# A change to a kernel

A Trainium2 kernel in Tile. Each change is traced through the code before it is run; then its result is given, and at the end why.

## The inputs

From the reference program:

~~~python
D_MODEL = 1024
BATCH = 1
SEQ = 128
DEPTH = 1
DEC_BATCH = 1
DEC_SEQ = 512
PAST_LEN = 128
GRID_W = 64
HA = 4
DKA = 128
DVA = 128
WA = HA * DVA
HB = 8
NB = 64
WB = HB * NB
R_DECAY = 64
R_AAA = 64
R_GATE = 128
RWKV_COLS = 3 * WB + 2 * R_DECAY + 2 * R_AAA + R_GATE
HC = 4
DHC = 128
WC = HC * DHC
D_FF = 2816
HGRN_CHUNK = 32
MLSTM_CHUNK = 64
RMS_EPS = 1e-6
RWKV_LN_EPS = 64e-5
IN_WIDTHS = (HA * DKA, HA * DKA, HA * DKA, WA, WA, RWKV_COLS, WC, WC, WC, WC, 4 * HC, 3 * D_MODEL)
D_IN = 3 * HA * DKA + 2 * WA + RWKV_COLS + 4 * WC + 4 * HC + 3 * D_MODEL
F32 = jnp.float32
kernel_name = 'hybrid_bidir_recurrent_diffusion_step'
~~~

The reference program's inputs, by name, type and shape:

~~~text
x_prompt: float32 [1, 128, 1024]
x_sample: float32 [1, 512, 1024]
state_hgrn: float32 [1, 1, 2, 4, 128, 128]
state_rwkv: float32 [1, 1, 2, 8, 64, 64]
state_mlstm_C: float32 [1, 1, 2, 4, 128, 128]
state_mlstm_n: float32 [1, 1, 2, 4, 128]
state_mlstm_m: float32 [1, 1, 2, 4]
c: float32 [1, 1024]
c_ctx: float32 [1024]
w_ada: float32 [1, 1024, 6144]
b_ada: float32 [1, 6144]
norms: float32 [1, 4, 1024]
w_in: float32 [1, 1024, 9616]
hgrn_lb: float32 [1, 512]
hgrn_norm: float32 [1, 512]
rwkv_mu: float32 [1, 4, 1920]
rwkv_w0: float32 [1, 2, 512]
rwkv_w2: float32 [1, 2, 64, 512]
rwkv_a0: float32 [1, 2, 512]
rwkv_a2: float32 [1, 2, 64, 512]
rwkv_g2: float32 [1, 128, 512]
rwkv_kk: float32 [1, 512]
rwkv_ka: float32 [1, 512]
rwkv_rk: float32 [1, 512]
rwkv_ln: float32 [1, 2, 512]
mlstm_gate_b: float32 [1, 4, 4]
mlstm_norm: float32 [1, 512]
w_branch: float32 [1, 3, 512, 1024]
w_out: float32 [1, 1024, 1024]
w_ffn_in: float32 [1, 1024, 5632]
w_ffn_out: float32 [1, 2816, 1024]
~~~

## The kernel

This version passes the check below. Parts that the changes do not touch are left out, as marked.

~~~python
from contextlib import ExitStack
import numpy as np
import concourse.bass as bass
import concourse.tile as tile
from concourse import mybir
F32 = mybir.dt.float32
F32R = mybir.dt.float32r
F16 = mybir.dt.float16
U8 = mybir.dt.uint8
AF = mybir.ActivationFunctionType
ALU = mybir.AluOpType
# ... lines 12 to 17 stand in the diff
LAG0 = 0
LAG1 = 0
PJ2 = 4
HB = 2
ARB = 2
HSP = ()
PFO = (0, 1, 3, 5)
ADP = (0, 2)
VTB = 1
# ... lines 27 to 40 left out
YBB = 2
# ... lines 42 to 45 left out
KD = 8
C_DECAY = float(np.exp(-0.5))
LN2 = float(np.log(2.0))
HQ, HFF, HFB, HI, HG, RW = 0, 512, 1024, 1536, 2048, 2560
MQ, MK, MV, MO, MG, GT = 4480, 4992, 5504, 6016, 6528, 6544
RB = {"r": 0, "k": 4, "v": 8, "wlo": 12, "alo": 13, "glo": 14}
MIX = []
MIX_AT = {}
def _mix(name, start):
    MIX_AT[name] = len(MIX)
    MIX.append(start)
for _n in ("wlo", "alo", "glo"):
# ... lines 58 to 64 left out
for _h in range(4):
    for _n, _o in (("mq", MQ), ("mk", MK), ("mv", MV), ("mo", MO)):
        _mix(f"{_n}{_h}", _o + 128 * _h)
for _b in range(3):
    for _m in range(8):
        _mix(f"g{_b}_{_m}", GT + 1024 * _b + 128 * _m)
# ... lines 71 to 80 left out
for _n, _w in (("ident", 128), ("strict", 64), ("incl", 64), ("strict_b", 64),
# ... lines 82 to 87 left out
def _consts():
    c = np.zeros((128, NCC), np.float32)
    p = np.arange(128)[:, None]
    j = np.arange(128)[None, :]
# ... lines 92 to 95 left out
    s, t = p % 64, np.arange(64)[None, :]
    put("strict", (s < t) * 1.0)
    put("incl", (s <= t) * 1.0)
# ... lines 99 to 103 left out
    cols = np.zeros((128, 8))
# ... lines 105 to 110 left out
    tt = np.arange(T)[None, :] + 0 * p
    r = np.concatenate([(tt % 64 != 0), (s == t), (tt % 128 != 0)], axis=1)
    m = np.zeros((128, NMK))
# ... lines 114 to 122 left out
    p, j = p % 32, np.arange(32)[None, :]
    for i, h in enumerate((8, 4, 2, 1)):
        m[:, o + i * 32:o + (i + 1) * 32] = (p // (2 * h) == j // (2 * h)) & (p // h != j // h)
    m[:, o + 4 * 32:] = p == j
    return np.concatenate([c, m, r], axis=1).astype(np.float32)
def _blocks(w, starts, width=128):
    K = w.shape[0] // 128
    out = np.zeros((len(starts), 128, K, width), np.float32)
    for i, s in enumerate(starts):
        out[i] = w[:, s:s + width].reshape(K, 128, width).transpose(1, 0, 2)
    return out.reshape(len(starts), 128, K * width)
def _cols(a):
    return np.ascontiguousarray(a).reshape(-1, 128).T
def layout(i):
    g = {k: np.asarray(v) for k, v in i.items()}
    out = {}
    x = np.concatenate([g["x_sample"][0], g["x_prompt"][0]], axis=0)
    out["xT"] = x.T.reshape(KD, 128, T).transpose(1, 0, 2)
    out["cT"] = np.stack([g["c"][0], g["c_ctx"]], axis=1).reshape(KD, 128, 2).transpose(1, 0, 2)
    w_ada = g["w_ada"][0]
    out["wada"] = np.concatenate(
# ... lines 144 to 146 left out
    w_in = g["w_in"][0].copy()
    w_in[:, RW + 1536:RW + 1792] = w_in[:, [RW + j for j in mixed]]
    mu = g["rwkv_mu"].copy()
    mu[..., 1536:1792] = mu[..., mixed]
    wmix = _blocks(w_in, [max(s, 0) for s in MIX])
    mg = np.zeros((1024, 128), np.float32)
# ... lines 153 to 156 left out
    out["wbr"] = np.stack([g["w_branch"][0, b].reshape(4, 128, 4, 2, 128).transpose(2, 1, 3, 0, 4).reshape(4, 128, 1024)
# ... lines 158 to 164 left out
    pc = np.zeros((128, NPC), np.float32)
# ... lines 166 to 174 left out
    put("rk", _cols(g["rwkv_rk"]))
    put("ln", _cols(g["rwkv_ln"]))
    put("lb", _cols(g["hgrn_lb"]))
    put("hn", _cols(g["hgrn_norm"]))
    put("mn", _cols(g["mlstm_norm"]))
    for q in range(4):
        pc[32 * q:32 * q + 4, PC["gb"]] = g["mlstm_gate_b"][0, q]
    for d in range(2):
# ... lines 183 to 188 stand in the diff
    cn = np.zeros((128, 8, 129), np.float32)
    cn[:, :, :128] = g["state_mlstm_C"][0, 0].reshape(8, 128, 128).transpose(1, 0, 2)
    cn[:, :, 128] = g["state_mlstm_n"][0, 0].reshape(8, 128).T
    out["scn"] = cn
    out["cst"] = _consts()
    return {k: np.ascontiguousarray(v) for k, v in out.items()}
_INS = ["xT", "cT", "wada", "wmix", "wbr", "wout", "wff1", "wff2", "pcol", "wlr", "shg", "srw", "scn",
        "cst"]
_OUTS = [("yT", (128, KD, T)), ("ohg", (128, 8, 128)), ("orw", (128, 4, 2, 64)), ("ocn", (128, 8, 129)),
         ("om", (2, 4, 1))]
def unlayout(r):
# ... lines 200 to 206 left out
    return tuple(np.ascontiguousarray(a) for a in (y[None, TL:], y[None, :TL], hg, rw, c, n, m))
def build(tc, **A):
    nc = tc.nc
    dve, act, pe, pool, sp = nc.vector, nc.scalar, nc.tensor, nc.gpsimd, nc.sync
    X = ExitStack()
    def tt(out, a, b, op):
        dve.tensor_tensor(out, a, b, op)
    def mul(out, a, b):
        tt(out, a, b, ALU.mult)
    def stt(out, a, s, b, op0, op1):
        dve.scalar_tensor_tensor(out, a, s, b, op0, op1)
    def ts(out, a, s1, s2=None, op0=ALU.mult, op1=ALU.add):
# ... lines 219 to 222 left out
    def mm(out, lhsT, rhs, start=True, stop=True):
        pe.matmul(out, lhsT=lhsT, rhs=rhs, start=start, stop=stop)
    def f32(ap):
        return ap.bitcast(F32)
    with ExitStack() as top:
        cp = top.enter_context(tc.tile_pool(name="const", bufs=1))
        ps = top.enter_context(tc.tile_pool(name="ps", bufs=2, space=PSUM))
        pj_x = ExitStack()
        def pj_pool(bufs):
            pj_x.close()
            return pj_x.enter_context(tc.tile_pool(name="pj", bufs=bufs, space=PSUM))
# ... lines 234 to 239 left out
        sp.dma_start(cT, A["cT"])
        sp.dma_start(pcol, A["pcol"])
        act.dma_start(cols, A["cst"][:, CC["cols"]:CC["cols"] + 8])
        def C(n, w=128):
            return cst[:, CC[n]:CC[n] + w]
# ... lines 245 to 248 left out
        def run(g):
            for _ in g:
# ... lines 251 to 253 left out
        def wload(src, n=1024, pool_=None):
            raw = (raw_p if pool_ is None else pool_).tile([128, 1024], F32, name="raw")
            sp.dma_start(raw[:, :n], src)
            return raw
        def wsplit(src, n=1024, pool_=None, keep=None, raw=None):
            raw = raw or wload(src, n, pool_)
            out = []
            for o in range(0, n, 512):
# ... lines 262 to 264 left out
                act.copy(hi[:, :w], raw[:, o:o + w])
# ... lines 266 to 268 left out
                else:
                    tt(lo[:, :w], raw[:, o:o + w], f32(hi[:, :w]), ALU.subtract)
# ... lines 271 to 274 left out
        def half_proj(wts, x, KB, n, evac, acc=None, ks=None):
            acc = acc or pj_p[0].tile([128, HN], F32, name="pj")
            for k in ks or range(KB):
                hi, lo, o = wts[k]
                for i, (a, b) in enumerate(passes((hi, lo), x)):
                    bk = b[k] if isinstance(b, list) else b[:, k]
                    mm(acc, a[:, o:o + 128], half(bk, n), k == 0 and i == 0, k == KB - 1 and i == 2)
# ... lines 282 to 298 left out
        def whole(g):
            n = sum(1 for _ in g)
            for _ in range(n):
                yield
        def half(t, n):
            return t[:, n * HN:(n + 1) * HN]
        def to_sb(t, scale=1.0):
            def f(acc, n):
                act.activation(half(t, n), acc, AF.Copy, scale=scale)
# ... lines 308 to 314 left out
        def ada_part(acc, raw, k0, w):
            for a in range(1024 // w):
                k = k0 + a
                q = slice(32 * (k % 4), 32 * (k % 4) + 32)
                mm(acc[q], sc32[:, k], raw[:, a * w:a * w + w], k < 4, k >= 4)
        def ada_columns(o, rows, n):
            col_ = pj_p[0].tile([128, 4, 2], F32, name="col_", tag="pj")
            for m in range(n):
                mm(col_[:, m], rows[:, m * 128:m * 128 + 128], cols[:, COL_SEL:COL_SEL + 2])
            tt(mod[:, o:o + n], col_[:, :n], P("b_ada", o, n).unsqueeze(2).to_broadcast([128, n, 2]), ALU.add)
        def ada_first(pool_, rows_p):
            last = None
            for b in range(4):
                acc = pj_p[0].tile([128, 512], F32, name="acc", tag="pj")
# ... lines 329 to 331 left out
                act.copy(rows, acc)
# ... lines 333 to 343 left out
        def modcols(i_norm, j_scale, a, k0=0, n=4):
            stt(a[:, k0:k0 + n], mod[:, j_scale * 8 + k0:j_scale * 8 + k0 + n], 1.0,
                P("norms", i_norm * 8 + k0, n).unsqueeze(2).to_broadcast([128, n, 2]), ALU.add, ALU.mult)
        RANGES = ((0, TL, 0), (TL, T, 1))
        def sq_add(S, b, pool_, first, r=slice(0, T)):
            if first:
                act.activation(S[:, r], b, AF.Square)
            else:
                sq = pool_.tile([128, r.stop - r.start], F32, name="sq", bufs=2)
                act.activation(sq, b, AF.Square)
                tt(S[:, r], S[:, r], sq, ALU.add)
# ... lines 355 to 362 left out
            S = pool_.tile([128, T], F32, name="S")
# ... lines 364 to 394 left out
        with tc.tile_pool(name="st0", bufs=1) as s0, tc.tile_pool(name="rawa", bufs=ADAB) as rawa:
            xT = s0.tile([128, KD, T], F32, name="xT")
            for k in range(0, KD, 2):
                sp.dma_start(xT[:, k:k + 2], A["xT"][:, k:k + 2])
            rstd = rms_rstd([xT[:, k] for k in range(KD)], s0, 1024.0)
            for k in range(KD):
                mul(xT[:, k], xT[:, k], rstd)
            raws = ada_first(rawa, s0)
            ones2 = s0.tile([128, 128], F32, name="ones2")
            sp.dma_start(ones2, A["cst"][:, CC["bones"]:CC["bones"] + 128])
            stage = s0.tile([128, NMK + T + 64], F32, name="stage")
            sp.dma_start(cst, A["cst"][:, :CC["caus"]])
            sp.dma_start(stage, A["cst"][:, NCC:NCC + NMK + T + 64])
# ... lines 408 to 414 left out
            act.copy(bones, ones2)
# ... lines 416 to 430 left out
        def by_token(dst, src, ps, tag="A"):
            for c0, n in CP:
                tr = ps.tile([128, 4, 128], F32, name="btr", tag=tag)
                for i in range(n):
                    pe.transpose(tr[:, i], src[:, (c0 + i) * 128:(c0 + i + 1) * 128], ident)
                act.copy(dst[:, c0:c0 + n, 0:128], tr[:, :n])
# ... lines 437 to 439 left out
        def fill():
            def to_dram(i, name, raw=False):
                def ev(acc, n):
                    gs = gt_p.tile([128, HN], F32, name="gs")
                    if raw:
                        act.copy(gs, acc)
                    else:
                        act.activation(gs, acc, AF.Tanh, scale=0.5)
                    sp.dma_start(half(gates[i], n), gs)
                yield from whole(mixproj(name, h, ev))
                filled.add(i)
            def ada_units():
                last = None
                for u in range(16):
                    acc = pj_p[0].tile([128, 256], F32, name="acc", tag="pj")
# ... lines 455 to 459 left out
                    act.copy(rows[:, :256], acc)
# ... lines 461 to 465 left out
            todo = {"g": [(b * 8 + m, f"g{b}_{m}") for b in range(3) for m in range(8)],
# ... lines 467 to 477 left out
        at = [0]
# ... lines 479 to 489 left out
        def run_over(main, under, rate):
            a = 0.0
            for _ in main:
# ... lines 493 to 499 left out
        with ExitStack() as rs:
            HE = pool if 0 else dve
            pj_p[0] = pj_pool(2)
            ps1 = rs.enter_context(tc.tile_pool(name="ps1", bufs=1, space=PSUM))
            lw = rs.enter_context(tc.tile_pool(name="lw", bufs=1))
            rk_p = rs.enter_context(tc.tile_pool(name="rkv", bufs=1))
            tp = rs.enter_context(tc.tile_pool(name="rtmp", bufs=2))
            dp = rs.enter_context(tc.tile_pool(name="rdir", bufs=1))
            gp = rs.enter_context(tc.tile_pool(name="rgrp", bufs=2))
# ... lines 509 to 515 left out
            tt(cc[:, 1], P("mu", 0, 15), P("mu", 15, 15), ALU.add)
            tt(cc[:, 0], P("mu", 30, 15), P("mu", 45, 15), ALU.add)
            tt(cc[:, 0], cc[:, 0], cc[:, 1], ALU.add)
            ts(cc, cc, -1.0, 1.0)
            E = [lw.tile([128, 2, 4, 64], F16, name=f"E{l}") for l in range(6)]
            for e_ in E:
                pool.tensor_copy(e_.rearrange("p d c t -> p (d c) t"), i2h.unsqueeze(1).to_broadcast([128, 8, 64]))
            N16 = lw.tile([128, 2, 4, 2, 64], F16, name="N16")
            pool.memset(N16, 0.0)
            minv = msk[:, 0:12 * 64].rearrange("p (d l t) -> p d l t", d=2, l=6)
            def shifted(name, j, out):
# ... lines 527 to 534 left out
                stt(o3[:, :, 1:], r3[:, :, :63], mu(0), o3[:, :, 1:], ALU.mult, ALU.add)
                stt(o3[:, :, :63], r3[:, :, 1:], mu(1), o3[:, :, :63], ALU.mult, ALU.add)
                c = TL + 64
                stt(out[:, c:c + 1], raw[:, c - 1:c], mu(0), out[:, c:c + 1], ALU.mult, ALU.add)
                stt(out[:, c - 1:c], raw[:, c:c + 1], mu(1), out[:, c - 1:c], ALU.mult, ALU.add)
                stt(out[:, 64:TL], raw[:, :TL - 64], mu(2), out[:, 64:TL], ALU.mult, ALU.add)
                stt(out[:, :TL - 64], raw[:, 64:TL], mu(3), out[:, :TL - 64], ALU.mult, ALU.add)
                yield
            lo_ = [lw.tile([128, T], F32, name=f"lo{d}") for d in range(2)]
            glo = lw.tile([128, T], F32, name="glo_t")
            for d in range(2):
                run(shifted(("wlo", "alo")[d], 12 + d, lo_[d]))
                act.activation(lo_[d][0:64], lo_[d][0:64], AF.Tanh)
            run(shifted("glo", 14, glo))
            act.activation(glo, glo, AF.Tanh, scale=0.5)
            ts(glo, glo, 0.5, 0.5)
            HS = ((0, 64), (64, 128))
# ... lines 552 to 555 left out
            D2 = range(2)
            def rwkv_pair(p, R):
                r, k, nkk, VT, wl = [R[x] for x in ("r", "k", "nkk", "VT", "wl")]
                Pe, PL, iP, ta = [None] * 2, [None] * 2, [None] * 2, [None] * 2
                done = [{} for _ in range(3)]
                def elem():
                    for d in D2:
                        tw = dp.tile([128, T], F32, name=f"tw{d}")
# ... lines 564 to 572 stand in the diff
                        dve.tensor_tensor_scan(tw[:, ::st], r64, tw[:, ::st], 0.0, ALU.mult, ALU.add)
                        yield
                        Pe[d] = dp.tile([128, 10, 65], F32, name=f"Pe{d}")
                        edge, last = (0, 64) if d == 0 else (64, 0)
                        pool.memset(Pe[d][:, :, edge:edge + 1], 1.0)
                        act.activation(Pe[d][:, :, CUR[d]], v4(tw), AF.Exp, scale=-0.5 * C_DECAY)
                        act.activation(tw, tw, AF.Exp, scale=0.5 * C_DECAY)
                        PL[d] = dp.tile([128, 10], F32, name=f"PL{d}", bufs=2)
                        pool.tensor_copy(PL[d], Pe[d][:, :, last])
                        iP[d], ta[d] = v4(tw), v4(ta_)
# ... lines 583 to 590 stand in the diff
                    mul(AX[:, :n, 1], v4(r)[:, cs], Pe[d][:, cs, CUR[d]])
                    mul(m2, m2, v4(k)[:, cs])
                    yield
                    for e, (s0_, s1_) in enumerate(HS):
                        q0, q1 = HS[1 - e]
                        stt(BK[s0_:s1_, :n, e], m1[s0_:s1_], -0.5, iP[d][s0_:s1_, cs], ALU.mult, ALU.mult)
                        mul(BK[s0_:s1_, :n, 1 - e], m2[s0_:s1_], iP[d][s0_:s1_, cs])
                        pool.tensor_copy(SV[q0:q1, d, :n, e], VT[q0:q1, cs])
                    yield
                def prepare(gi):
                    g = done[gi]
# ... lines 602 to 608 stand in the diff
                    for d in D2:
                        AX.append(gp.tile([128, 4, 2, 64], F32, name=f"AX{d}"))
# ... lines 611 to 640 stand in the diff
                        for d in D2:
                            for i in range(n):
                                for e, (s0_, s1_) in enumerate(HS):
                                    f(d, i, e, slice(s0_, s1_))
                    Y = E[0]
                    for e, (s0_, s1_) in enumerate(HS):
                        act.copy(N16[s0_:s1_, :, :n, e], NA[s0_:s1_, :, e, :n])
                        dve.copy_predicated(Y[s0_:s1_, :, :n], mki(0, s0_, s1_), NA[s0_:s1_, :, e, :n])
# ... lines 649 to 671 stand in the diff
                    act.copy(Xf[:, :, :n], xp[:, :, :n])
# ... lines 673 to 725 stand in the diff
                            for d in D2:
                                c = c0[d] + ii[d]
# ... lines 728 to 742 stand in the diff
                    if gi == 0:
                        act.copy(dst[:, 0:8], oc.rearrange("p d i t -> p (d i) t"))
                    elif gi == 1:
                        for d in D2:
                            tt(dst[:, c0[d]:c0[d] + n], dst[:, c0[d]:c0[d] + n], oc[:, d], ALU.add)
                    else:
                        act.copy(dst[:, 8:10], oc[:, 0, :2])
                        tt(dst[:, 8:10], dst[:, 8:10], oc[:, 1, :2], ALU.add)
                    yield
                return elem, prepare, scan
            def head_sum(b, eng):
                hi = tp.tile([128, HN], F32R, name="s_hi", bufs=1)
                lo = tp.tile([128, HN], F32R, name="s_lo", bufs=1)
                act.copy(hi, b)
                eng.tensor_tensor(lo, b, f32(hi), ALU.subtract)
                acc = ps.tile([128, HN], F32, name="hs", tag="A")
                mm(acc, bones, hi, True, False)
                mm(acc, bones, lo, False, True)
                return acc
# ... lines 762 to 772 stand in the diff
                nkk = rk_p.tile([128, T], F32, name="nkk", bufs=RB2)
                t1 = tp.tile([128, T], F32, name="t")
                act.activation(t1, k, AF.Square, scale=P("kk", p))
                for n in range(2):
                    ts(half(nkk, n), head_sum(half(t1, n), HE), 1e-24, op0=ALU.max)
                act.activation(nkk, nkk, AF.Ln, scale=float(2 ** 18))
                act.activation(nkk, nkk, AF.Exp, scale=-0.5, bias=col(COL_9LN2))
                stt(nkk, k, P("kk", p), nkk, ALU.mult, ALU.mult)
                ts(nkk, nkk, -1.0)
                VT = rk_p.tile([128, 10, 64], F32, name="VT", bufs=VTB)
                dve.tensor_copy(vx[:, T:], vx[:, :64])
                for a in range(2):
                    for b0 in (0, 4):
                        nb = min(4, 5 - b0)
                        tr = ps.tile([128, 4, 128], F32, name="vtr", tag="A")
                        for i in range(nb):
                            o = (b0 + i) * 128 + 64 * a
                            pe.transpose(tr[:, i], vx[:, o:o + 128], ident)
                        lo_c, hi_c = 2 * b0 + a, (2 * b0 + 1 + a) % 10
                        act.copy(VT[0:64, lo_c:lo_c + 2 * nb - 1:2], tr[0:64, :nb, 64:128])
                        dve.tensor_copy(VT[64:128, hi_c:hi_c + 2 * nb - 1:2], tr[64:128, :nb, 0:64])
                yb = rk_p.tile([128, T], F32, name="yb", bufs=YBB)
                t2 = tp.tile([128, T], F32, name="t")
                stt(t2, r, P("rk", p), k, ALU.mult, ALU.mult)
                for n in range(2):
# ... lines 798 to 804 stand in the diff
                t3 = tp.tile([128, T], F32, name="t")
                act.activation(t3, cen, AF.Square)
                rs_ = tp.tile([128, T], F32, name="t")
                for n in range(2):
                    act.activation(half(rs_, n), head_sum(half(t3, n), dve), AF.Ln, scale=1.0 / 64, bias=col(COL_EPS64))
                act.activation(rs_, rs_, AF.Exp, scale=-0.5)
                stt(cen, cen, P("ln", p), rs_, ALU.mult, ALU.mult)
# ... lines 812 to 818 stand in the diff
            def fronts():
                for p in range(4):
                    yield from rwkv_front(p, Rs[p])
            fr = fronts()
            def front_ahead():
                for x in fr:
                    yield
                    while at[0] < 3 and Rs[at[0] + 1].get("ready"):
                        yield
            def chain(*gens):
# ... lines 829 to 835 stand in the diff
                for p in range(4):
                    while not Rs[p].get("ready"):
                        yield next(fr)
                    at[0] = p
                    elem, prepare, scan = rwkv_pair(p, Rs[p])
                    for gi in range(3):
                        g = chain(elem(), prepare(0)) if gi == 0 else prepare(gi)
                        yield from weave((last, SRATE[p]), (g, 1.0)) if last else g
                        last = scan(gi)
                        if gi == 2:
# ... lines 846 to 848 left out
        with ExitStack() as ms, ExitStack() as mr:
            y2 = ExitStack()
            y_p = y2.enter_context(tc.tile_pool(name="yac", bufs=1, side="right", reuse_waits="tile"))
            ya = y_p.tile([128, 2, 4, T], F32R, name="ya")
            yc = y_p.tile([128, 4, T], F32, name="yc")
            def y_split(y, hd, t):
                act.copy(y[:, 0, hd], t)
                tt(y[:, 1, hd], t, f32(y[:, 0, hd]), ALU.subtract)
# ... lines 857 to 859 left out
            ps2 = ms.enter_context(tc.tile_pool(name="ps2", bufs=HB, space=PSUM, reuse_waits="tile"))
# ... lines 861 to 863 left out
            sp.dma_start(r128, A["cst"][:, NCC + NMK + T + 64:])
            sp.dma_start(caus, A["cst"][:, CC["caus"]:CC["cols"]].rearrange("p (a b) -> p a b", b=128))
# ... lines 866 to 868 left out
            tt(lb[:, 0], P("lb", 0, 4), P("lb", 0, 4), ALU.subtract)
            act.activation(lb[:, 0], lb[:, 0], AF.Exp)
            dve.reciprocal(lb[:, 1], lb[:, 0])
            mul(lb[:, 1], lb[:, 0], lb[:, 1])
            tt(lb[:, 1], lb[:, 1], lb[:, 1], ALU.subtract)
# ... lines 874 to 878 left out
            def hgrn_head(hd):
# ... lines 880 to 887 left out
                b, kd, qe, SSs, zs, ls, khs, ebs = [], [], [], [], [], [], [], []
                D2 = range(2)
                for d in D2:
                    z = ht.tile([128, T], F32, name="hT1")
                    yield from mixproj(f"hf{'fb'[d]}{hd}", h, to_sb(z))
                    zs.append(z)
                for d in D2:
                    l = ht.tile([128, T], F32, name="hT2")
                    act.activation(l, zs[d], AF.Abs)
                    act.activation(l, l, AF.Exp, scale=-1.0)
                    ls.append(l)
# ... lines 899 to 901 left out
                for d in D2:
# ... lines 903 to 905 left out
                    stt(kk_, zs[d], 0.0, l, ALU.max, ALU.add)
                    act.activation(kk_, kk_, AF.Exp, scale=-1.0)
                    stt(l, zs[d], 0.0, l, ALU.min, ALU.subtract)
                    st = 1 if d == 0 else -1
                    dve.tensor_tensor_scan(bb[:, ::st], r128, l[:, ::st], 0.0, ALU.mult, ALU.add)
                    b.append(bb)
                    kd.append(kk_)
                    yield
                for d in D2:
                    end = 127 if d == 0 else 0
                    kh = ht.tile([128, T], F32, name="hT1")
                    tt(c5(kh), c5(b[d])[:, :, end:end + 1].to_broadcast([128, 5, 128]), c5(b[d]), ALU.subtract)
                    act.activation(kh, kh, AF.Exp)
                    mul(kh, kh, kd[d])
# ... lines 920 to 923 left out
                    mul(q_, q_, q)
                    khs.append(kh)
                    qe.append(q_)
                    ebs.append(eb)
                    yield
                for d in D2:
                    S = hb.tile([128, 4, 128], F32, name=f"hS{d}")
                    sp.dma_start(S[:, 0 if d == 0 else 3], A["shg"][:, d * 4 + hd])
                    cs = (0, 1, 2, 4) if d == 0 else (3, 2, 1, 4)
                    tr = ps2.tile([128, 4, 128], F32, name="htr", tag="H")
                    for i, c in enumerate(cs):
                        pe.transpose(tr[:, i], khs[d][:, c * 128:(c + 1) * 128], ident)
                    kt = ht.tile([128, 4, 128], F32, name="hkt", bufs=1)
                    act.copy(kt, tr)
                    pr = ps2.tile([128, 4, 128], F32, name="hpr", tag="H")
                    for i, c in enumerate(cs):
                        mm(pr[:, i], kt[:, i], v[:, c])
                    for i, c in enumerate(cs[:3]):
                        cn = c + 1 if d == 0 else c - 1
                        stt(S[:, cn], S[:, c], ebs[d][:, c:c + 1], pr[:, i], ALU.mult, ALU.add)
                    fs = ht.tile([128, 128], F32, name="hfs")
                    act.copy(fs, pr[:, 3])
                    sp.dma_start(A["ohg"][:, d * 4 + hd], fs)
                    SSs.append(S)
# ... lines 948 to 950 left out
                def level(T1, T2, hh):
                    w = max(hh, 32)
                    g = ps2.tile([128, 5, w], F32, name="hg_", tag="H")
                    for c in range(5):
                        for b in range(128 // w):
                            o, t = c * 128 + b * w, c * 128 + (b ^ (hh >= 32)) * w
                            mm(g[b * w:(b + 1) * w, c], T1[:, o:o + w], T2[:, t:t + w])
                    if hh >= 32:
                        for b in range(128 // w):
                            R, t = slice(b * w, (b + 1) * w), (b ^ 1) * w
                            if b % 2:
                                act.copy(AT[R, :, t:t + w], g[R])
                            else:
                                dve.tensor_copy(AT[R, :, t:t + w], g[R])
                    elif hh == 16:
                        act.copy(AD, g)
                    else:
                        o = 12 * 64 + (8, 4, 2, 1, 0).index(hh) * 32
                        dve.copy_predicated(AD, msk[:, o:o + 32].unsqueeze(1).to_broadcast([128, 5, 32]), g)
                for hh in (64, 32, 16, 8, 4, 2, 1):
                    n = T // (2 * hh)
                    def lr(t):
# ... lines 973 to 976 left out
                    (fl, fr), (bl, br) = lr(b[0]), lr(b[1])
                    (l1, r1), (l2, r2) = lr(T1), lr(T2)
                    fm = fl[:, :, hh - 1:hh].to_broadcast([128, n, hh])
                    bm = br[:, :, 0:1].to_broadcast([128, n, hh])
                    pool.tensor_tensor(l1, fm, fl, ALU.subtract)
                    pool.tensor_tensor(r1, bm, br, ALU.subtract)
                    tt(l2, bl, bm, ALU.subtract)
                    tt(r2, fr, fm, ALU.subtract)
                    act.activation(T1, T1, AF.Exp)
                    act.activation(T2, T2, AF.Exp)
                    mul(l1, l1, lr(kd[0])[0])
                    mul(r1, r1, lr(kd[1])[1])
                    mul(T2, T2, q)
# ... lines 990 to 992 left out
                tt(T1, kd[0], kd[1], ALU.add)
                level(T1, q, 0)
                for b in range(4):
                    R = slice(b * 32, b * 32 + 32)
                    (pool if b in ADP else dve).tensor_copy(AT[R, :, b * 32:b * 32 + 32], AD[R])
# ... lines 998 to 1023 left out
                for c0, n in CP:
                    tr = ps2.tile([128, 4, 128], F32, name="hotr", tag="H")
# ... lines 1026 to 1039 left out
            ROWS = (32, 96)
            def mlstm_gates():
# ... lines 1042 to 1057 left out
                for d in range(2):
                    R = slice(ROWS[d], ROWS[d] + 4)
# ... lines 1060 to 1085 left out
                for d in range(2):
                    R = slice(ROWS[d], ROWS[d] + 4)
# ... lines 1088 to 1094 left out
                for a in range(2):
                    for c0, n in ((0, 4), (4, 1)):
                        tr = ps.tile([128, 4, 128], F32, name="mtr", tag="A")
# ... lines 1098 to 1121 left out
            def mlstm_head(hd, mt):
                k = mt.tile([128, T], F32, name="mk", bufs=1)
# ... lines 1124 to 1126 left out
                k = mt.tile([128, T], F32, name="mk", bufs=1)
# ... lines 1128 to 1132 left out
                for c0, n in CP:
                    s_ = ps.tile([128, 4, 128], F32, name="ms", tag="A")
# ... lines 1135 to 1202 left out
                for c0, n in ((0, 4), (4, 1)):
                    tr = ps.tile([128, 4, 128], F32, name="mhtr", tag="A")
# ... lines 1205 to 1225 left out
        with tc.tile_pool(name="gsig", bufs=2, reuse_waits="tile") as gsig_p:
# ... lines 1227 to 1287 left out
            rows = ps.tile([128, HN], F32, name="rr", tag="A")
# ... lines 1289 to 1306 left out
        with tc.tile_pool(name="op", bufs=1, reuse_waits="tile") as op_:
# ... lines 1308 to 1312 left out
            def load_x(k, n):
                xin.append(op_.tile([128, HN], F32, name="xi", bufs=KD))
# ... lines 1315 to 1317 left out
            def after_out(n):
                r1 = rstd_out(S1, sql, n, op_)
                S2 = op_.tile([128, HN], F32, name="S2", bufs=2)
# ... lines 1321 to 1375 left out
        NA = NAK
# ... lines 1377 to 1380 left out
        for j, wg, wu, u, sg in early[::-1]:
# ... lines 1382 to 1387 left out
        for j in range(EW + 1, 22):
            wg = wsplit(A["wff1"][2 * j + 1])
# ... lines 1390 to 1398 left out
        with tc.tile_pool(name="fo", bufs=1, reuse_waits="tile") as fo:
# ... lines 1400 to 1443 left out
~~~

## The check

Each version is built for the chip and then run in the instruction-level simulator with its race detector on. The run must end, and the outputs must be finite and agree with the reference within bounds. A version can fail by a data race, a semaphore race, a deadlock, NaN or inf, wrong values, a read of memory that it has not written, or a refusal by the build. The simulator fills memory that was never written with NaN and refuses most reads of bytes that still belong to an earlier tile. Tile gives a tile its slot at its first write; tiles of one tag take their slots in the order in which the code first writes them, while other ready work may be reordered; a deadlock over slots is found when the kernel is built. The race detector takes semaphore waits and drains, with what follows from them, as order. Queue order serves between TensorE's matmuls and transposes, except in the row-tile case below; on another engine it does not order a compute instruction's write after an earlier compute instruction's read, whatever the distance. It also counts as data races, when nothing orders them, two engines on one PSUM bank and 32-partition quadrant, reads included; two matmuls from different row tiles of one tiling mode into one bank and quadrant; and two Pool instructions in which different Q7 cores both read or both write the same 16 partitions, the cores being counted from each operand's start partition. A wait on an engine's compute instruction covers its earlier compute instructions. Most reads of SBUF or PSUM bytes last written under another tensor's name are refused, padding included.

## Change 1, to the kernel above

~~~diff
--- before.py
+++ after.py
@@ -12,6 +12,7 @@
 PSUM = bass.MemoryType.PSUM
 T, TL, HN = 640, 512, 320
 BKB = 1
+PB = 3
 MLO = (1,)
 EARLY = ('wlo', 'alo')
 NAK = 10
@@ -183,6 +184,8 @@
         pc[32 + 64 * d:36 + 64 * d, PC["m0"]] = g["state_mlstm_m"][0, 0, d]
     out["pcol"] = pc
     lr = [np.concatenate([g["rwkv_w2"][0, d], g["rwkv_a2"][0, d]]) for d in range(2)] + [g["rwkv_g2"][0]]
+    lr = [np.concatenate([a[64 * e:64 * e + 64] if e == f else np.zeros((64, 512), np.float32) for f in range(2)])
+          for a in lr[:2] for e in range(2)] + lr[2:]
     out["wlr"] = np.stack([a.reshape(128, 4, 128) for a in lr]).transpose(1, 2, 0, 3)
     out["shg"] = g["state_hgrn"][0, 0].reshape(8, 128, 128).transpose(1, 0, 2)
     out["srw"] = g["state_rwkv"][0, 0].reshape(2, 4, 2, 64, 64).transpose(2, 4, 1, 0, 3).reshape(128, 4, 2, 64)
@@ -564,9 +567,8 @@
                         ta_ = dp.tile([128, T], F32, name=f"ta{d}")
                         for n in range(2):
                             for dst, e, i in ((tw, 0, d * 4 + p), (ta_, 1, 8 + d * 4 + p)):
-                                q0, q1 = HS[e]
                                 acc = ps.tile([128, HN], F32, name="lr", tag="A")
-                                mm(acc, wl[q0:q1, d], half(lo_[d][q0:q1], n))
+                                mm(acc, wl[:, 2 * d + e], half(lo_[d], n))
                                 act.activation(half(dst, n), acc, AF.Tanh, scale=0.5, bias=hw0[:, i:i + 1])
                         ts(tw, tw, 1.0, op0=ALU.add)
                         st = 1 if d == 0 else -1
@@ -583,8 +585,8 @@
                         yield
                 def operands(d, c0, n, AX, BK, SV):
                     cs = slice(c0, c0 + n)
-                    m1 = gp.tile([128, 4, 64], F32, name="m1", bufs=1)[:, :n]
-                    m2 = gp.tile([128, 4, 64], F32, name="m2", bufs=1)[:, :n]
+                    m12 = gp.tile([128, 2, 4, 64], F32, name="m12", tag="Df", bufs=1)
+                    m1, m2 = m12[:, 0, :n], m12[:, 1, :n]
                     act.activation(m2, ta[d][:, cs], AF.Identity, scale=hka[:, p:p + 1], bias=omk[:, p:p + 1])
                     stt(m1, ta[d][:, cs], 1.0, v4(nkk)[:, cs], ALU.add, ALU.mult)
                     mul(AX[:, :n, 0], v4(nkk)[:, cs], Pe[d][:, cs, PRV[d]])
@@ -602,7 +604,7 @@
                     n = GROUPS[0][gi][1]
                     c0 = [GROUPS[d][gi][0] for d in D2]
                     SV = gp.tile([128, 2, 4, 2, 64], F32, name="SV")
-                    NA = gp.tile([128, 2, 2, 4, 64], F32, name="NA", bufs=1)
+                    NA = gp.tile([128, 2, 2, 4, 64], F32, name="NA")
                     RR = gp.tile([128, 2, 2, 4, 64], F32, name="RR")
                     AX, BT = [], []
                     cv = None
@@ -611,30 +613,21 @@
                         BK = gp.tile([128, 4, 2, 64], F32, name="BK", bufs=BKB)
                         yield from operands(d, c0[d], n, AX[d], BK, SV)
                         strict, incl = (("strict", "incl"), ("strict_b", "incl_b"))[d]
-                        for e, (s0_, s1_) in enumerate(HS):
-                            p1 = ps1.tile([128, 4, 128], F32, name="p1", tag="B")
-                            for i in range(n):
-                                mm(p1[:, i], BK[s0_:s1_, i].rearrange("p a b -> p (a b)"), AX[d][s0_:s1_, i])
-                            def mk(nm):
-                                return C(nm, 64).unsqueeze(1).to_broadcast([128, n, 64])
-                            mul(NA[:, d, e, :n], p1[:, :n, 0:64], mk(strict))
-                            mul(RR[:, d, e, :n], p1[:, :n, 64:128], mk(incl))
-                            yield
-                        tr = ps1.tile([128, 4, 128], F32, name="tr", tag="B")
+                        def mk(nm):
+                            return C(nm, 64).unsqueeze(1).to_broadcast([128, n, 64])
+                        p1 = [ps1.tile([128, 4, 128], F32, name="p1", tag="B", bufs=PB) for _ in HS]
+                        for i in range(n):
+                            for e, (s0_, s1_) in enumerate(HS):
+                                mm(p1[e][:, i], BK[s0_:s1_, i].rearrange("p a b -> p (a b)"), AX[d][s0_:s1_, i])
+                        tr = ps1.tile([128, 4, 128], F32, name="tr", tag="B", bufs=PB)
                         BT.append(gp.tile([128, 4, 128], F32, name=f"BT{d}"))
                         for i in range(n):
                             pe.transpose(tr[:, i], BK[:, i].rearrange("p a b -> p (a b)"), ident)
+                        for e in range(2):
+                            mul(NA[:, d, e, :n], p1[e][:, :n, 0:64], mk(strict))
+                            mul(RR[:, d, e, :n], p1[e][:, :n, 64:128], mk(incl))
                         act.copy(BT[d][:, :n], tr[:, :n])
                         yield
-                    cv = ps1.tile([128, 2, 4, 64], F32, name="cv", tag="B")
-                    CV = gp.tile([128, 2, 4, 64], F32, name="CV")
-                    for d in D2:
-                        for i in range(n):
-                            for e, (s0_, s1_) in enumerate(HS):
-                                q0, q1 = HS[1 - e]
-                                mm(cv[s0_:s1_, d, i], NA[q0:q1, d, e, i], VT[q0:q1, c0[d] + i])
-                    act.copy(CV[:, :, :n], cv[:, :, :n])
-                    yield
                     def mki(l, a=0, b=128):
                         return minv[a:b, :, l].unsqueeze(2).to_broadcast([b - a, 2, n, 64])
                     def each(f):
@@ -649,23 +642,24 @@
                     X = gp.tile([128, 2, 4, 64], F16, name="X")
                     dve.transpose(X, Y)
                     for l in range(1, 6):
-                        q = ps1.tile([128, 2, 4, 64], F32, name="q", tag="B")
+                        q = ps1.tile([128, 2, 4, 64], F32, name="q", tag="B", bufs=PB)
                         for d in D2:
                             for i in range(n):
                                 mm(q[:, d, i], N16[:, d, i].rearrange("p a b -> p (a b)"), X[:, d, i])
                         dve.copy_predicated(E[l][:, :, :n], mki(l), q[:, :, :n])
                         yield
                         if l < 5:
-                            xt = ps1.tile([128, 2, 4, 64], F32, name="xt", tag="B")
+                            xt = ps1.tile([128, 2, 4, 64], F32, name="xt", tag="B", bufs=PB)
                             each(lambda d, i, e, s_: mm(xt[s_, d, i], Y[s_, d, i], E[l][s_, d, i]))
+                        y2 = ps1.tile([128, 2, 4, 64], F32, name="y2", tag="B", bufs=PB)
+                        each(lambda d, i, e, s_: mm(y2[s_, d, i], E[l][s_, d, i], Y[s_, d, i]))
+                        if l < 5:
                             X = gp.tile([128, 2, 4, 64], F16, name="X")
                             act.copy(X[:, :, :n], xt[:, :, :n])
-                        y2 = ps1.tile([128, 2, 4, 64], F32, name="y2", tag="B")
-                        each(lambda d, i, e, s_: mm(y2[s_, d, i], E[l][s_, d, i], Y[s_, d, i]))
                         Y = gp.tile([128, 2, 4, 64], F16, name="Y")
                         act.copy(Y[:, :, :n], y2[:, :, :n])
                         yield
-                    xp = ps1.tile([128, 2, 4, 64], F32, name="xp", tag="B")
+                    xp = ps1.tile([128, 2, 4, 64], F32, name="xp", tag="B", bufs=PB)
                     each(lambda d, i, e, s_: mm(xp[s_, d, i], Y[s_, d, i], i2h[s_]))
                     Xf = gp.tile([128, 2, 4, 64], F32, name="Xf", bufs=1)
                     Df = gp.tile([128, 2, 4, 64], F32, name="Df", bufs=1)
@@ -673,53 +667,56 @@
                     id2 = C("id2", 64).unsqueeze(1).unsqueeze(1).to_broadcast([128, 2, n, 64])
                     tt(Df[:, :, :n], id2, xp[:, :, :n], ALU.subtract)
                     yield
-                    rr = ps1.tile([128, 2, 4, 64], F32, name="rr", tag="B")
+                    rr = ps1.tile([128, 2, 4, 64], F32, name="rr", tag="B", bufs=PB)
                     each(lambda d, i, e, s_: mm(rr[s_, d, i], NA[s_, d, e, i], Xf[s_, d, i]))
-                    R16 = gp.tile([128, 2, 4, 64], F16, name="R16", bufs=1)
+                    R16 = gp.tile([128, 2, 4, 64], F16, name="R16", tag="X")
                     tt(R16[:, :, :n], Df[:, :, :n], rr[:, :, :n], ALU.add)
                     yield
-                    dy = ps1.tile([128, 2, 4, 64], F32, name="dy", tag="B")
+                    dy = ps1.tile([128, 2, 4, 64], F32, name="dy", tag="B", bufs=PB)
                     each(lambda d, i, e, s_: mm(dy[s_, d, i], R16[s_, d, i], Y[s_, d, i]))
                     Yf = gp.tile([128, 2, 4, 64], F32, name="Yf")
                     tt(Yf[:, :, :n], dy[:, :, :n], Y[:, :, :n], ALU.add)
-                    g.update(AX=AX, SV=SV, RR=RR, BT=BT, Y=Yf, CV=CV, c0=c0, n=n)
+                    g.update(AX=AX, SV=SV, NA=NA, RR=RR, BT=BT, Y=Yf, c0=c0, n=n)
                     yield
                 def scan(gi):
-                    AX, SV, RR, BT, Y, CV, c0, n = [done[gi][x] for x in ("AX", "SV", "RR", "BT", "Y", "CV", "c0", "n")]
+                    AX, SV, NA, RR, BT, Y, c0, n = [done[gi][x] for x in ("AX", "SV", "NA", "RR", "BT", "Y", "c0", "n")]
                     z = ps1.tile([128, 3, 2, 64], F32, name="z")
-                    oc = ps1.tile([128, 2, 4, 64], F32, name="oc")
+                    Ss = done[0]["Sn"] if gi == 1 else gp.tile([128, 4, 2, 64], F32, name="Ss")
+                    if gi == 0:
+                        done[0]["Sn"] = gp.tile([128, 4, 2, 64], F32, name="Ss")
+                    St = [Ss[:, 0]]
                     if gi != 1:
-                        St = gp.tile([128, 2, 64], F32, name="St")
                         if gi == 0:
-                            sp.dma_start(St, A["srw"][:, p])
+                            sp.dma_start(St[0], A["srw"][:, p])
                         else:
-                            pool.memset(St, 0.0)
-                    else:
-                        St = done[0]["St"]
-                    CV8 = CV.rearrange("p d i t -> p (d i) t")
+                            pool.memset(St[0], 0.0)
                     SV8 = SV.rearrange("p d i e t -> p (d i) e t")
                     for j in range(n):
                         ii = (j, n - 1 - j)
                         both = slice(ii[0], 4 + ii[1] + 1, 4 + ii[1] - ii[0])
                         final = gi == 2 and j == n - 1
                         more = j + 1 < n or gi != 1
-                        zs = gp.tile([128, 2, 64], F32, name="zs")
+                        zs = gp.tile([128, 2, 64], F32, name="zs", bufs=1)
+                        for d in D2:
+                            for e, (s0_, s1_) in enumerate(HS):
+                                q0, q1 = HS[1 - e]
+                                mm(z[s0_:s1_, 0, d], NA[q0:q1, d, e, ii[d]], SV[q0:q1, d, ii[d], e], d == 0, False)
                         for d in D2:
                             for s0_, s1_ in HS:
-                                mm(z[s0_:s1_, 0, d], AX[d][s0_:s1_, ii[d], 0], St[s0_:s1_, d])
-                        tt(zs, z[:, 0], CV8[:, both], ALU.add)
+                                mm(z[s0_:s1_, 0, d], AX[d][s0_:s1_, ii[d], 0], St[j][s0_:s1_, d], False, True)
+                        dve.tensor_copy(zs, z[:, 0])
                         if more:
-                            sp_ = gp.tile([128, 2, 64], F32, name="sp_")
+                            sp_ = gp.tile([128, 2, 64], F32, name="sp_", bufs=1)
                             for d in D2:
                                 c = c0[d] + ii[d]
-                                pool.tensor_scalar(sp_[:, d], St[:, d], PL[d][:, c:c + 1], None, ALU.mult)
+                                pool.tensor_scalar(sp_[:, d], St[j][:, d], PL[d][:, c:c + 1], None, ALU.mult)
                         for d in D2:
                             for s0_, s1_ in HS:
                                 mm(z[s0_:s1_, 1, d], Y[s0_:s1_, d, ii[d]], zs[s0_:s1_, d])
                         dve.tensor_copy(SV8[0:64, both, 0], z[0:64, 1])
                         act.copy(SV8[64:128, both, 1], z[64:128, 1])
                         if more:
-                            S2 = gp.tile([128, 2, 64], F32, name="St")
+                            S2 = Ss[:, j + 1] if j < 3 else done[0]["Sn"][:, 0]
                             for d in D2:
                                 for e, (s0_, s1_) in enumerate(HS):
                                     mm(z[s0_:s1_, 2, d], BT[d][:, ii[d], 64 * e:64 * e + 64], SV[:, d, ii[d], e])
@@ -728,15 +725,18 @@
                                 stt(S2[:, d], z[:, 2, d], PL[d][:, c:c + 1], sp_[:, d], ALU.mult, ALU.add)
                             if final:
                                 sp.dma_start(A["orw"][:, p], S2)
-                        for d in D2:
+                            St.append(S2)
+                        yield
+                    oc = ps1.tile([128, 2, 4, 64], F32, name="oc", tag="B", bufs=PB)
+                    for d in D2:
+                        for i in range(n):
+                            for e, (s0_, s1_) in enumerate(HS):
+                                mm(oc[s0_:s1_, d, i], SV[:, d, i, e], RR[:, d, e, i], d == 0 and i == 0, False)
+                    for d in D2:
+                        for i in range(n):
+                            j = i if d == 0 else n - 1 - i
                             for s0_, s1_ in HS:
-                                mm(oc[s0_:s1_, d, ii[d]], St[s0_:s1_, d], AX[d][s0_:s1_, ii[d], 1], True, False)
-                            for e, (s0_, s1_) in enumerate(HS):
-                                mm(oc[s0_:s1_, d, ii[d]], SV[:, d, ii[d], e], RR[:, d, e, ii[d]], False, True)
-                        if more:
-                            St = S2
-                        yield
-                    done[gi]["St"] = St
+                                mm(oc[s0_:s1_, d, i], St[j][s0_:s1_, d], AX[d][s0_:s1_, i, 1], False, True)
                     if gi == 0:
                         R["osum"] = rk_p.tile([128, T], F32, name="osum")
                     dst = v4(R["osum"])
@@ -762,11 +762,13 @@
             def rwkv_front(p, R):
                 r = rk_p.tile([128, T], F32, name="r", bufs=RB2)
                 k = rk_p.tile([128, T], F32, name="k", bufs=RB2)
-                wl = rk_p.tile([128, 3, 128], F32, name="wl", bufs=2)
-                sp.dma_start(wl, A["wlr"][:, p])
+                wl = rk_p.tile([128, 4, 128], F32, name="wl")
+                wg = rk_p.tile([128, 128], F32, name="wg", bufs=2)
+                sp.dma_start(wl, A["wlr"][:, p, 0:4])
+                sp.dma_start(wg, A["wlr"][:, p, 4])
                 vx = rk_p.tile([128, T + 64], F32, name="v")
                 v = vx[:, :T]
-                R.update(r=r, k=k, v=v, wl=wl)
+                R.update(r=r, k=k, v=v, wl=wl, wg=wg)
                 yield from shifted(f"r{p}", RB["r"] + p, r)
                 yield from shifted(f"k{p}", RB["k"] + p, k)
                 yield from shifted(f"v{p}", RB["v"] + p, v)
@@ -798,7 +800,7 @@
                     mul(half(yb, n), head_sum(half(t2, n), HE), half(v, n))
                 R.update(nkk=nkk, VT=VT, yb=yb, ready=True)
                 yield
-            def rwkv_post(p, osum, wl, yb):
+            def rwkv_post(p, osum, wg, yb):
                 cen = tp.tile([128, T], F32, name="t")
                 for n in range(2):
                     stt(half(cen, n), head_sum(half(osum, n), dve), -1.0 / 64, half(osum, n), ALU.mult, ALU.add)
@@ -812,7 +814,7 @@
                 stt(cen, cen, P("ln", 4 + p), yb, ALU.add, ALU.add)
                 for n in range(2):
                     acc = ps.tile([128, HN], F32, name="gg", tag="A")
-                    mm(acc, wl[:, 2], half(glo, n))
+                    mm(acc, wg, half(glo, n))
                     mul(half(yb, n), half(cen, n), acc)
                 sp.dma_start(yd[p], yb)
             Rs = [{} for _ in range(4)]
@@ -829,7 +831,7 @@
                 for g in gens:
                     yield from g
             def finish(p):
-                rwkv_post(p, Rs[p]["osum"], Rs[p]["wl"], Rs[p]["yb"])
+                rwkv_post(p, Rs[p]["osum"], Rs[p]["wg"], Rs[p]["yb"])
                 yield
             def rwkv():
                 last = None
~~~

### Trace

1. The hunks, in order.
- `PB = 3`: slot count for PSUM tag "B".
- `wlr`: five slabs; the first four are zero-padded to 128 rows.
- `lr` matmul: `wl[:, 2 * d + e]` against all 128 partitions of `lo_[d]`.
- `m1`, `m2` become halves of `m12`, tag "Df", bufs=1.
- `NA` goes from 1 to 2 bufs.
- `p1` becomes two live tiles of tag "B", with matmuls alternating over e. `cv` and `CV` are removed.
- `q`, `xt`, `y2`, `xp`, `rr`, `dy` get bufs=PB; the `X` copy moves after the `y2` matmuls; `R16` joins tag "X".
- `scan`: states in `Ss` [128,4,2,64]; the `NA`·`SV` product accumulates in `z[:, 0]`; `zs` and `sp_` get bufs=1; `oc` is computed after the loop, in tag "B".
- `wl` [128,4,128] with one slot; new `wg` with two.

2. PSUM banks. `ps` tag A 2, `pj` 2, tag B 3, `z` 1 (1536 B, padded): 8. Before it was 2+2+1+1+1 (`oc`) = 7. Eight banks is the limit and is met. SBUF: `NA` +4 KiB, `Ss` 4 KiB against `St` 1 KiB, `wl`+`wg` 3 KiB as before. Against that, `CV` −4 KiB, `m1`/`m2` −2 KiB, `R16` −1 KiB, `zs` and `sp_` −1 KiB. Net −1 KiB.

3. Low-rank projection. Slab order is d0e0, d0e1, d1e0, d1e1, g2, so `2 * d + e` and index 4 are right. Slab e holds rows 64e..64e+63 of the old matrix and zeros elsewhere. `lo_[d]` is written on all 128 partitions by `shifted`, since both halves were read before. The product equals the old one.

4. `p1`. `p1[0]` takes row tile 0 and `p1[1]` row tile 64, in two live tiles and so two banks. `tr` is the third slot. All three are read after they are written; the weave can put `oc` between, which step 9 takes.

5. Tag "Df". Write order per group: `m12` (d=0), `m12` (d=1), `Df`, then the next `m12`. `m12` is last read in `operands`; `Df` is last read by the `R16` add. No reader needs a later tile of the tag. Tag "X", two slots: at each level the new `X` replaces one whose `q` matmuls are done; `R16` follows `X` of l=4 and needs only the slot of l=3. Both sizes match.

6. `z[:, 0]`: tiles and bank. With n=4, j=0, `ii = (0, 3)`. First loop:
- d0 e0: out partitions 0:64, operands 64:128, so row 64, column 0, start.
- d0 e1: out 64:128, operands 0:64, row 0, column 64, start.
- d1: the same two tiles, columns 64:128 of the bank, no start.

Second loop, `mm(z[s0_:s1_, 0, d], AX[d][s0_:s1_, ii[d], 0], St[j][s0_:s1_, d], False, True)`:
- e0: row 0, column 0, out 0:64.
- e1: row 64, column 64, out 64:128.

Flags first. The Trainium skill, "PSUM — Partial Sum Buffer", says a start clears the bits over the bank and the quadrants written, and a later matmul overwrites where a bit is clear. d0 clears, d1 overwrites its own columns, the second loop adds. The arithmetic holds. The right-hand operand `SV[q0:q1, d, ii[d], e]` was filled from `VT[q0:q1, cs]` in `operands`, and the scan writes only `SV8[0:64, both, 0]` and `SV8[64:128, both, 1]`, the other halves. So it equals the old `VT` operand.

7. Is the row-tile rule kept in `z`? Quadrants 0 and 1 of the bank are written by row tile 64 (first loop, e0) and then by row tile 0 (second loop, e0). Both are 64×64 matmuls, so one tiling mode. Quadrants 2 and 3 get row 0 and then row 64. The same skill page says different row tiles may not use one bank at once, that software must synchronise them, and that such writes into one bank and quadrant raised the collision error. The check says queue order does not serve across row tiles. What orders the two groups?
- The second loop waits for `AX` (DVE, in `prepare`) and `St[j]` (the DMA at gi=0, j=0; the `stt` of step j−1 later).
- None of those producers waits on the first loop of the same step. `St[j]` is produced before it: the first loop itself must wait for that `stt`, which reads `z[:, 2, d]` in the same bank.
- No instruction of another engine stands between the loops; `dve.tensor_copy(zs, z[:, 0])` comes after both.
- Two TensorE instructions on one tile get queue order only from Tile.

In the old code the crossed products went to `cv`, their own tile, where each quadrant saw one row tile, and the DVE add joined the two. That removed block carried the separation. In the new code matmuls 3 and 5 of every step (row 64, then row 0, out 0:64) share bank and quadrant with no semaphore between them. This is a data race, first at p=0, gi=0, j=0, on every schedule.

The following `z[s0_:s1_, 1, d]` matmuls wait on `zs`, so they are ordered after both loops.

8. `Ss` slots. Tag "Ss" has two slots. First writes: `Ss` of gi=0 (DMA), `Sn` (j=3 of gi=0, at `[:, 0]`), `Ss` of gi=2 (memset), which takes the slot freed after the `oc` matmuls of gi=0. For gi=1, n=4: `S2` goes to `Sn[:, 1..3]`; at j=3 `more` is false, so `Sn[:, 0]` is not overwritten. For gi=2, n=2: `Ss[:, 1]`, `Ss[:, 2]`, the last sent to `orw`. `St[j]` is indexed only for j<n. Every read follows a write.

9. `oc`. First loop: K=128, M=64, start only at d=0, i=0 for each e; the other columns overwrite on clear bits. Second loop: out 0:64 from row 0 and out 64:128 from row 64, one row tile per quadrant, in a different tiling mode from the first loop. The index `j = n - 1 - i` inverts `ii`. `SV[:, d, i, e]` is final after its step. `oc` is written and read with no yield between, and each "B" tile in `prepare` is also read before its yield, so slots rotate without a cycle.

10. `wl` with one slot. The load for p+1 waits for `elem` of pair p, which the code reaches in pair p's first group. The order of the p+1 load against the `fill` DMAs on the SP queue is in lines left out. `wg` has two slots and the lifetime the old `wl` had. `NA` with two slots matches `SV` and `RR`, also held until `scan`.

11. Weighing. Space, flags, indices and tag rotation close on printed lines. The `wl` slot is at most a possible build deadlock, with no cycle visible. The fault of step 7 is certain on every schedule: two row tiles of the 64×64 mode accumulate into the same quadrants of `z` with queue order only. The build should succeed, and the run is forecast to stop on a PSUM bank race in the first scan step.

Verdict before the run: it fails with a data race (chance of passing: 27 in 100).

### Result

The version failed with a data race.

~~~text
PsumBankConflict: PSUM bank conflict (core 0): PE WRITE(z_1560) and the earlier PE WRITE(z_1560) both use PSUM bank 7, partitions 0-31, and nothing orders them: the earlier instruction is PE instruction #508 and engine PE is only synchronized with PE instructions through #502. PSUM collision: two Tensor Engine matmuls from different row tiles (stationary operands at SBUF partitions 64 and 0, tiling mode 64x64) write the same PSUM bank quadrant (partitions 0-63 and 0-63) without ordering. The PE array runs different row tiles of one tiling mode concurrently; on trn2 this is NRT error 1004 (PSUM_COLLISION) at 4 or more fp32 columns per matmul and silently wrong sums at 1-2 columns.
Prior Instruction I-1567 :  PE Matmult wait:S[DVE_49]>=169 out=[dt.float32@z_1560_set+64:[[384, 64], [1, 64]]] in=[dt.float32@SV_1030_set+66432:[[1024, 64], [1, 64]], dt.float32@NA_1031_set+66240:[[1024, 64], [1, 64]]] start_tensor_calc=False stop_tensor_calc=False tile_size=(64, 64) tile_position=(64, 0) 
Current Instruction I-1569 :  PE Matmult wait:S[DMAHW4_49]>=64 out=[dt.float32@z_1560_set:[[384, 64], [1, 64]]] in=[dt.float32@Ss_1561_set:[[512, 64], [1, 64]], dt.float32@AX0_1033_set:[[512, 64], [1, 64]]] start_tensor_calc=False stop_tensor_calc=True tile_size=(64, 64) tile_position=(0, 0) 
~~~

## Trying a fix

Step 7 found this: the prior instruction I-1567 (NA, SV, tile position (64, 0)) and I-1569 (Ss, AX0, position (0, 0)) both write z_1560 on partitions 0-63 in 64x64 mode, with PE waited on only through #502. The crossed product needs the full 128 rows, as `oc` uses, with zeros in the unfilled `SV` half.

~~~diff
--- before.py
+++ after.py
@@ -598,4 +598,5 @@
                         stt(BK[s0_:s1_, :n, e], m1[s0_:s1_], -0.5, iP[d][s0_:s1_, cs], ALU.mult, ALU.mult)
                         mul(BK[s0_:s1_, :n, 1 - e], m2[s0_:s1_], iP[d][s0_:s1_, cs])
+                        pool.memset(SV[s0_:s1_, d, :n, e], 0.0)
                         pool.tensor_copy(SV[q0:q1, d, :n, e], VT[q0:q1, cs])
                     yield
@@ -700,6 +701,5 @@
                         for d in D2:
                             for e, (s0_, s1_) in enumerate(HS):
-                                q0, q1 = HS[1 - e]
-                                mm(z[s0_:s1_, 0, d], NA[q0:q1, d, e, ii[d]], SV[q0:q1, d, ii[d], e], d == 0, False)
+                                mm(z[s0_:s1_, 0, d], NA[:, d, e, ii[d]], SV[:, d, ii[d], e], d == 0, False)
                         for d in D2:
                             for s0_, s1_ in HS:
~~~

The crossed product now runs in 128x64 mode, so each quadrant of `z` sees one 64x64 row tile. `NA` is written on all 128 rows and the zeroed half adds nothing; the scan overwrites it only after `zs` is read. The half-wide memsets keep Pool cores on the same partitions as the copies and take no space. The build already passed, so the remaining risk is a later fault that this race hid, such as one in `oc` or `Ss`. Chance of passing: 85 in 100.

The patched version stopped with an error in the simulator.

~~~text
RuntimeError: I-1575: start=False matmul into z_1564 outside an open accumulation group in that PSUM bank (none started, already stopped, or the data belongs to another group): missing start=True?
~~~

### A second try, on top of the first

The first try's cause held: the run is past the old conflict pair, and another fault that it hid now shows. Counted from the former numbers shifted by four, I-1571 and I-1572 are the d=1 crossed products, I-1573 and I-1574 the d=0 state products, and I-1575 the d=1, e=0 state product. The d=0, e=0 crossed product opens one group for both directions in partitions 0-63. Its d=0 state product passes stop=True and closes it, so I-1575 adds to a stopped group. The change's `False, True` in that loop set this off. Stop has to come only with the last matmul per half: d == 1. The second `oc` loop has the same slip and needs stop at d == 1 and i == n - 1. More starts would clear bits still needed.

~~~diff
--- before.py
+++ after.py
@@ -704,5 +704,5 @@
                         for d in D2:
                             for s0_, s1_ in HS:
-                                mm(z[s0_:s1_, 0, d], AX[d][s0_:s1_, ii[d], 0], St[j][s0_:s1_, d], False, True)
+                                mm(z[s0_:s1_, 0, d], AX[d][s0_:s1_, ii[d], 0], St[j][s0_:s1_, d], False, d == 1)
                         dve.tensor_copy(zs, z[:, 0])
                         if more:
@@ -737,5 +737,5 @@
                             j = i if d == 0 else n - 1 - i
                             for s0_, s1_ in HS:
-                                mm(oc[s0_:s1_, d, i], St[j][s0_:s1_, d], AX[d][s0_:s1_, i, 1], False, True)
+                                mm(oc[s0_:s1_, d, i], St[j][s0_:s1_, d], AX[d][s0_:s1_, i, 1], False, d == 1 and i == n - 1)
                     if gi == 0:
                         R["osum"] = rk_p.tile([128, T], F32, name="osum")
~~~

Each 64-partition half of `z[:, 0]` and of `oc` now has one start first and one stop last, and the readers follow the stop. `ada_part` already keeps separate starts and stops per quadrant, so the halves may close apart. Space, order and arithmetic stay as they were. The remaining risk is a fault later in the scan that neither run reached, such as the mixed tiling modes in `oc`, or values out of bounds. Chance of passing: 84 in 100.

The patched version passed the check.

The run confirms that the race and the group error are both gone; the patched version was not run on a chip. The patch cures the fault: the crossed product keeps its place in `z`, with full-height operands and no wait added between the two loops. It gives up the 64-row form, whose two row tiles could overlap, and adds four Pool memsets per group. The same stop flag was mended in `oc`.

## Why change 1 failed

The deciding rule, from the check and the Trainium skill, "PSUM — Partial Sum Buffer": two row tiles of one tiling mode may not write one bank and quadrant unordered. Before the change the crossed products had their own tile `cv`, and the DVE add joined them. A chip would likely be harmed (not run): the page measured error 1004 at 4 or more fp32 columns, and these write 64.

The second fault has its own rule: the simulator refuses an accumulating matmul, issued as `mm` issues it here, after its group has stopped. The groups open per quadrant, so a stop belongs only to the last matmul of each half. By the same page `last_mm` has no observable effect on the chip, so this one would likely do no harm there.

The trace in hindsight. Step 7 decided the first fault, and its matmuls 3 and 5 are the pair in the message. Steps 6 and 9 missed the second: they checked the start flags and the written bits, which hold, but not that `False, True` stops a group at d=0 that d=1 still adds to. Step 11 repeats the slip where it counts the flags among the points that close.

Two side remarks are wrong, and neither bears on the verdict. In step 4 the weave cannot put `oc` between the writes and the reads of `p1` and `tr`, since no `yield` stands there. In step 7 "`St[j]` is produced before it" holds only where an `stt` makes the state: at gi=0, j=0 it comes from a DMA that only the second loop waits for, and at gi=2, j=0 from `pool.memset(St[0], 0.0)`, which the step omits.

The build raised no deadlock, which settles the doubt of step 10 about `wl` with one slot, a doubt that rested on left-out lines; the eight banks of step 2 fit too. The patched version leaves `wl`, `Ss`, tag "Df" and the order of the `oc` matmuls alone and passed, so nothing speaks against steps 5 and 8, or against step 9 but for its stop flags.

To carry over. When a product is moved into another product's PSUM tile to accumulate there, list the row tile (the operands' start partition), the tiling mode, the output partitions and the start and stop flags of each matmul. Two row tiles of one tiling mode on one bank and quadrant need an order between them that follows from a semaphore wait or a drain; separate PSUM tiles, or a full-height operand padded with zeros, avoid the case. Start belongs to the first matmul of the group and stop to the last.
